# A change to a kernel

A Trainium2 kernel in raw Bass. Each change is traced through the code before it is run; then its result is given, and at the end why.

## The inputs

From the reference program:

~~~python
D_MODEL = 1024
BATCH = 1
SEQ = 512
DEPTH = 1
N_MIXERS = 2
N_HYENA_LAYERS = (DEPTH + N_MIXERS - 1) // N_MIXERS
N_NA_LAYERS = DEPTH // N_MIXERS
GRID_W = 64
RMS_EPS = 1e-6
HY_SHORT_CONV = 3
HY_EMB_DIM = 33
HY_N_BANDS = (HY_EMB_DIM - 1) // 2
HY_FILTER_WIDTH = 64
HY_FAST_DECAY_PCT = 0.3
HY_SLOW_DECAY_PCT = 1.5
HY_DECAY_TARGET = 1e-2
NA_HEADS = 16
NA_HEAD_DIM = D_MODEL // NA_HEADS
NA_KH = 8
NA_KW = 16
FFN_HIDDEN = -(-8 * D_MODEL // (3 * 256)) * 256
DEPTH_2 = 2
CHUNK = 64
N_MEM = 256
A_GROUPS = 4
A_GROUP_DIM = 128
A_WIDTH = A_GROUPS * A_GROUP_DIM
A_BLOCK = 128
FOX_HEADS = 8
FOX_HEAD_DIM = 64
FOX_WIDTH = FOX_HEADS * FOX_HEAD_DIM
Q_BLOCK = 128
POOL_WINDOWS = (2, 4, 8, 16)
POOL_GROUP_DIM = 128
POOL_WIDTH = len(POOL_WINDOWS) * POOL_GROUP_DIM
CONV_WIDTH = 512
CONV_K = 3
MIX_WIDTH = 1024
EVEN_IN = 2 * A_WIDTH + 3 * FOX_WIDTH + FOX_HEADS
ODD_IN = POOL_WIDTH + 3 * CONV_WIDTH
XA_HEADS = 4
XA_HEAD_DIM = 128
XA_WIDTH = XA_HEADS * XA_HEAD_DIM
def setup_inputs(seed=0):
    out = dict(first_inputs(seed))
    for name, value in second_inputs(seed + 1).items():
        if name != "x":
            out[name + "_2"] = value
    return out
def setup_inputs(seed=0):
    import zlib
    import numpy as np
    out = dict(_drawn_inputs(seed))
    spreads = {}
    factors = {'norm_ffn': 2.74,
     'hy_f_b1': 8.0,
     'hy_f_b2': 8.0,
     'hy_f_b3': 8.0,
     'hy_f_freq': 8.0,
     'g_xa_2': 8.0,
     'g_mem_2': 5.503,
     'xa_gq_2': 8.0,
     'xa_gk_2': 8.0,
     'e_g_qn_2': 6.017,
     'e_g_kn_2': 5.236,
     'o_s_pool_2': 2.932}
    for name, (base, spread) in spreads.items():
        noise = np.random.default_rng([zlib.crc32(name.encode()), seed]).standard_normal(out[name].shape)
        drawn = base * np.exp(spread * noise) if base else spread * noise
        out[name] = __import__('jax').numpy.asarray(drawn.astype(out[name].dtype))
    for name, factor in factors.items():
        out[name] = (out[name] * factor).astype(out[name].dtype)
    return out
~~~

## The kernel

This version passes the check below. Parts that the changes do not touch are left out, as marked.

~~~python
import math
from contextlib import ExitStack, contextmanager
import numpy as np
import concourse.bass as bass
from concourse import mybir
P = 128
T = 512
D = 1024
KT = D // P
TT = T // P
FF = -(-(8 * D) // (3 * 256)) * 256
FT = FF // P
M = 256
BLK = 2048
HALF_BLK = BLK // 2
BLK_HALVES = (slice(0, HALF_BLK), slice(HALF_BLK, BLK))
EPS = 1e-6
NEG = -1e30
HEADS, HD = 8, 64
XH, XD = 4, 128
CH = 64
MIXED_AT = 58 * 1024
# ... lines 23 to 25 left out
HALF = D // 2
# ... lines 27 to 101 left out
    def __init__(self, sem, step=1):
        self.sem, self.step, self.n, self.i, self.per = sem, step, 0, None, 0
    def value(self, back=0):
        v = self.step * (self.n - back)
        return v if self.i is None else self.i * (self.step * self.per) + v
    def next(self, k=1):
        self.n += k
        return self.value()
# ... lines 110 to 119 left out
def build(nc, ins, out):
    F32, F32R, I32 = mybir.dt.float32, mybir.dt.float32r, mybir.dt.int32
    ALU = mybir.AluOpType
    ACT = mybir.ActivationFunctionType
    AX = mybir.AxisListType
# ... lines 125 to 139 left out
    small = at("small", [P, 136])
# ... lines 141 to 158 left out
    def c(name, n, lo=0):
        return ca[:, CA[name] + lo:CA[name] + lo + n]
    def par(name, k=0, rows=P):
# ... lines 162 to 170 left out
    put, _ = area()
# ... lines 172 to 182 left out
    e_hi = put("e_hi", [P, TT, HALF], F32R)
    e_lo = put("e_lo", [P, TT, HALF], F32R)
    o_hi = put("o_hi", [P, TT, HALF], F32R)
    o_lo = put("o_lo", [P, TT, HALF], F32R)
# ... lines 187 to 193 left out
    late_h, _ = area(h3_at)
# ... lines 195 to 197 left out
    padded, _ = area(tmp_at)
    zbuf = [padded(f"zpad{j}", [P, T + 2]) for j in range(2)]
    tap_abs = tmp[3:5]
    net, _ = area(zpad_at)
# ... lines 202 to 209 left out
    eo = at("eo", [P, 2, TT, HALF], offset=x_at)
# ... lines 211 to 214 left out
    e_hi, e_lo, o_hi, o_lo = [[first, at(f"{name}1", [P, TT, HALF], F32R, offset=a_at + 4 * TT * HALF * i)]
                              for i, (name, first) in enumerate((("e_hi", e_hi), ("e_lo", e_lo), ("o_hi", o_hi), ("o_lo", o_lo)))]
    for half, start in enumerate((eo_at, a_at)):
# ... lines 218 to 221 left out
    put, _ = area()
# ... lines 223 to 227 left out
    late, _ = area()
# ... lines 229 to 235 left out
    late, _ = area(v_at)
# ... lines 237 to 245 left out
    late, _ = area(pos[0] + 8192)
# ... lines 247 to 249 left out
    late, _ = area(pos[0] + 16384 + 8192)
# ... lines 251 to 253 left out
    late, _ = area(tmp_at)
# ... lines 255 to 259 left out
    late, _ = area(a_at)
# ... lines 261 to 273 left out
    m_hi = put("m_hi", [P, KT, M], F32R)
    m_lo = put("m_lo", [P, KT, M], F32R)
# ... lines 276 to 278 left out
    xv_hi = put("xv_hi", [P, 2, T], F32R)
    xv_lo = put("xv_lo", [P, 2, T], F32R)
# ... lines 281 to 285 left out
    xpt_hi = [put(f"xpt_hi{i}", [P, 2, T], F32R) for i in range(2)]
    xpt_lo = [put(f"xpt_lo{i}", [P, 2, T], F32R) for i in range(2)]
    sq_xq = at("sq_xq", [P, XH, T], offset=xpt_at)
    late_x, _ = area(mem_at)
    xo_hi = late_x("xo_hi", [P, XH, T], F32R)
    xo_lo = late_x("xo_lo", [P, XH, T], F32R)
    put, _ = area()
# ... lines 293 to 297 left out
    put, _ = area(region + MIXED_AT)
# ... lines 299 to 302 left out
    aux = ctx.enter_context(nc.psum_tensor("aux", [P, 4, 512], F32))
    def sem(name):
        return ctx.enter_context(nc.semaphore(name))
# ... lines 306 to 309 left out
    w_passed = sem("w_passed")
    acc_ready = sem("acc_ready")
    acc_free = sem("acc_free")
    aux_ready = sem("aux_ready")
    aux_free = sem("aux_free")
    act_input = sem("act_input")
    act_result = sem("act_result")
    act_step = sem("act_step")
# ... lines 318 to 323 stand in the diff
    y_hi_ready = sem("y_hi_ready")
    y_lo_ready = sem("y_lo_ready")
# ... lines 326 to 334 left out
    in_even, in_pool = sem("in_even"), sem("in_pool")
    in_x_again = sem("in_x_again")
# ... lines 337 to 342 stand in the diff
    CROSS_BLOCKS = [FOX_BLOCK + 2, FOX_BLOCK + 2 + 8 + FT + 12 + 8 + 4]
    n_blocks = [0]
    block_outs = []
    mark, acc_mark = {}, {}
# ... lines 347 to 373 left out
    def _(pe):
        lo_seen, acc_freed, aux_freed = Count(w_lo_ready), Count(acc_free), Count(aux_free)
        inputs, squares, scaled = Count(pe_input), Count(sq_ready), Count(probs_scaled)
        n_acc, n_aux, scores = [0], [0], [0]
        def block_done(outs):
            block_outs.append(outs + scores[0] if outs else 0)
            if outs:
                scores[0] = 0
        def open_acc(name=None):
            acc_mark[name] = n_acc[0]
            if n_acc[0] >= 4:
                pe.wait_ge(acc_free, acc_freed.next())
            n_acc[0] += 1
            return acc[:, (n_acc[0] - 1) % 4, :]
        def open_aux(name=None):
            if n_aux[0] >= 4:
                pe.wait_ge(aux_free, aux_freed.next())
            mark[name] = n_aux[0]
            n_aux[0] += 1
            return aux[:, (n_aux[0] - 1) % 4, :]
        def aux_result(name):
            pe.wait_ge(aux_free, mark[name] + 1)
        def operand(k=1):
            pe.wait_ge(pe_input, inputs.next(k))
        def second_half():
            pe.wait_ge(w_lo_ready, lo_seen.next())
        def block_in(k, width, whole=False):
            pe.wait_ge(w_lo_ready, lo_seen.next(2 if whole else 1))
            s = len(block_outs) % 2
            return [w[s][:, 0:k * width].rearrange("p (k c) -> p k c", k=k) for w in (w_hi, w_lo)]
        def exact(o, l_hi, l_lo, r_hi, r_lo, start, stop):
            nc.tensor.matmul(o, l_hi, r_hi, start=start, stop=False)
            nc.tensor.matmul(o, l_hi, r_lo, start=False, stop=False)
            return nc.tensor.matmul(o, l_lo, r_hi, start=False, stop=stop)
        def acc_result(name):
            pe.wait_ge(acc_free, acc_mark[name] + 1)
        def wide_block(r_hi, r_lo, kt=KT, outs=2, between=None, wait_from=KT, n=T, rows=P, name=None,
                       inside=None, each=None, low_from=KT):
            wh, wl = block_in(kt, rows * outs, whole=kt * rows * outs <= HALF_BLK)
            for o in range(outs):
                bank = open_acc((name, o))
                for k in range(kt):
# ... lines 416 to 425 left out
                    cs = slice(o * rows, (o + 1) * rows)
# ... lines 427 to 432 left out
        def token_blocks(l_hi, l_lo, tiles, name=None, between=None, inside=None):
            banks = []
            for b in range(2):
                wh, wl = block_in(4, 512)
                for t in range(tiles):
                    if inside and (b, t) == (0, 2):
                        inside()
                    if b == 0:
                        banks.append(open_acc((name, t)))
                    for k in range(4):
                        if t == 0 and k == 2:
                            second_half()
                        ts = slice(t * P, (t + 1) * P)
                        last = exact(banks[t], l_hi[:, 4 * b + k, ts], l_lo[:, 4 * b + k, ts], wh[:, k, :], wl[:, k, :],
                                     b == 0 and k == 0, b == 1 and k == 3)
                    if b == 1:
                        last.then_inc(acc_ready, 1)
                if b == 0:
                    last.then_inc(w_passed, 1)
                block_done(tiles if b else 0)
                if between and b == 0:
                    between()
        def stats(sums=sumsq, wait=True):
# ... lines 456 to 459 left out
        def stats_columns(*sums):
# ... lines 461 to 465 left out
            last.then_inc(aux_ready, 1)
        def transposes(name, parts, in_acc=False):
# ... lines 468 to 471 left out
            last.then_inc(acc_ready if in_acc else aux_ready, 1)
        def plain(name, l, r, rows=P, n=T):
            bank = open_aux(name)
            nc.tensor.matmul(bank[0:rows, 0:n], l, r, start=True, stop=True).then_inc(aux_ready, 1)
# ... lines 476 to 485 left out
        def layer(j):
            if j:
                pe.wait_ge(sine_ready, j)
            plain(("layer", j), (fw1, fw2, fw3)[j][:, :], (hbuf if j else feat)[:, :], rows=64)
# ... lines 490 to 504 left out
        def taps(half, n):
# ... lines 506 to 509 left out
            for r in range(2):
                bank = open_aux(("taps", half, n, r))
                if last_taps and r:
                    for j in range(2):
                        open_aux(("spare", j))
                nc.tensor.matmul(bank, h3[:, n * P:(n + 1) * P], f_wout[:, r, :], start=True, stop=True)\
                    .then_inc(aux_ready, 3 if last_taps and r else 1)
        def x_stats():
            parameters()
# ... lines 519 to 529 stand in the diff
                transposes(("s", half, t), [s_t[:, 4 * half + ct, 256 * j:256 * (j + 1)]
                                            .rearrange("c (n two) -> c two n", two=2)[:, par, :] for ct in range(4)],
                           in_acc=in_acc)
        def tap_norms():
            pe.wait_ge(tap_sum, 2 * TT)
            for j in range(3):
                open_aux(("no norm", j))
            bank = open_aux("norms")
            for h, sums in enumerate((sumsq, sq)):
                for ct in range(4):
# ... lines 540 to 547 stand in the diff
                        r_hi, r_lo = [tile[half] for tile in ((e_hi, e_lo), (o_hi, o_lo))[trig]]
                    else:
                        r_hi, r_lo = s_hi[half], s_lo[half]
                    bank = open_acc(name) if in_acc else open_aux(name)
                    cs = slice(256 * trig + P * f, 256 * trig + P * (f + 1))
                    for n in (2 * par, 2 * par + 1):
                        last = exact(bank, fwd_hi[:, n, cs], fwd_lo[:, n, cs], r_hi[:, n, :], r_lo[:, n, :],
                                     n == 2 * par, n == 2 * par + 1)
                    last.then_inc(acc_ready if in_acc else aux_ready, 1)
        def inverse(half, in_acc):
            banks = [open_acc(("y", half, ct)) if in_acc else open_aux(("y", half, ct)) for ct in range(4)]
            for j in range(2):
                pe.wait_ge(y_lo_ready, 2 * (2 * half + j + 1))
                for ct in range(4):
                    cs = slice(ct * P, (ct + 1) * P)
# ... lines 563 to 567 left out
                    if j == 1:
                        last.then_inc(acc_ready if in_acc else aux_ready, 1)
        pe.wait_ge(acc_free, 12)
        signal(0, False)
        fwd_hi, fwd_lo = block_in(TT, 512, whole=True)
        pe.wait_ge(eo_ready, 2 * TT)
# ... lines 574 to 585 stand in the diff
        forward("G", 1, 1, True)
        forward("S", 1, 1, True)
        block_done(24)
        pe.wait_ge(in_x_again, 16)
        for k in range(KT):
            transposes(("x again", k), [x_again[:, t, k * P:(k + 1) * P] for t in range(TT)])
# ... lines 592 to 597 left out
        def out_transposes(k, first):
            pe.wait_ge(acc_free, first + k + 1)
            transposes(("out", k), [x[:, k, t * P:(t + 1) * P] for t in range(TT)])
        def swiglu(last=False):
            wide_block(a_hi, a_lo, inside=stats, wait_from=0)
# ... lines 603 to 609 left out
            for pair in range(4):
                banks = []
                for k0, k1 in DOWN:
                    wh, wl = block_in(k1 - k0, 256)
                    for o in range(2):
                        if k0 == 0:
                            banks.append(open_acc())
                        cs = slice(o * P, (o + 1) * P)
# ... lines 618 to 629 left out
                    if k1 != FT:
                        mm.then_inc(w_passed, 1)
# ... lines 632 to 638 left out
        def even_sums():
            pe.wait_ge(acc_free, n_acc[0] - 2)
# ... lines 641 to 660 left out
        wide_block(a_hi, a_lo, inside=even_sums, wait_from=0)
        wide_block(a_hi, a_lo, between=even_roots)
        pe.wait_ge(in_even, 16 * 4)
        transposes("w_sp", [w_sp[:, g, :] for g in range(4)])
        token_blocks(a_hi, a_lo, TT, name="g")
        wh, wl = block_in(KT, 8, whole=True)
        bank = open_acc("f")
# ... lines 668 to 672 left out
        token_blocks(a_hi, a_lo, TT, name="q", inside=gmlps)
# ... lines 674 to 677 left out
        token_blocks(a_hi, a_lo, TT, name="k", between=lambda: head_transposes("q", q_raw))
        token_blocks(a_hi, a_lo, TT, name="v", between=lambda: head_transposes("k", k_raw))
# ... lines 680 to 682 left out
        def mixed_values(p):
# ... lines 684 to 687 left out
            for i in range(2):
                hi, lo = [pt[i][p % len(pt[i])] for pt in (pt_hi, pt_lo)]
                kts = 2 + 2 * i
                for kt in range(kts):
                    qs = slice(P if kt == kts - 1 else 0, 2 * P)
                    out_cs = slice(2 * P * i + qs.start, 2 * P * (i + 1))
                    for j in range(2):
                        cs = slice(HD * j, HD * j + P)
# ... lines 696 to 698 left out
        for what, p, qt in FOX_PE:
# ... lines 700 to 726 left out
        wh, wl = block_in(KT, 256)
        banks = [open_acc(("mixed", o)) for o in range(2)]
        for o in range(2):
            cs = slice(o * P, (o + 1) * P)
# ... lines 731 to 739 left out
        for o in range(2):
            cs, k = slice(o * P, (o + 1) * P), KT - 1
            exact(banks[o], wh[:, k, cs], wl[:, k, cs], ye_hi[:, k, :], ye_lo[:, k, :], False, True).then_inc(acc_ready, 1)
        block_done(2)
        memory_transposes(0)
        for _ in range(3):
            wide_block(ye_hi, ye_lo)
        def cross(layer):
# ... lines 748 to 751 left out
            def query_columns(first):
                bank = open_aux("query_columns")
                for i in range(2):
                    pe.wait_ge(sq_ready, squares.next())
                    for t in range(TT):
                        last = nc.tensor.matmul(bank[:, TT * i + t:TT * i + t + 1], sq_xq[:, first + i, t * P:(t + 1) * P],
                                                ones[:, 0:1], start=True, stop=True)
                if first == 0:
# ... lines 760 to 769 stand in the diff
                        qs = slice((2 * j + e) * P, (2 * j + e + 1) * P)
                        last = exact(bank[:, e * M:(e + 1) * M], xq_hi[:, h, qs], xq_lo[:, h, qs],
                                     xk_hi[:, h, :], xk_lo[:, h, :], True, True)
                    last.then_inc(acc_ready, 1)
# ... lines 774 to 776 left out
                    transposes(("turned", layer, h, j),
                               [xp[h % 3][:, 2 * j + e, m * P:(m + 1) * P] for m in range(2) for e in range(2)])
# ... lines 779 to 785 stand in the diff
                    last = exact(bank, xv_hi[:, m, hs], xv_lo[:, m, hs], xpt_hi[h % 2][:, m, :], xpt_lo[h % 2][:, m, :],
                                 m == 0, m == 1)
                last.then_inc(aux_ready, 1)
            aux_result(("mem", layer, 3))
            token_blocks(m_hi, m_lo, 2, name=("key", layer))
            wide_block(a_hi, a_lo, wait_from=0, name=("query", layer, 0))
            key_transposes()
            wide_block(a_hi, a_lo, name=("query", layer, 1), inside=lambda: query_columns(0))
# ... lines 794 to 824 stand in the diff
        swiglu()
        wide_block(a_hi, a_lo, inside=stats, wait_from=0)
        wide_block(a_hi, a_lo)
# ... lines 828 to 840 left out
        swiglu(last=True)
    @block.vector
    def _(dve):
        V = nc.vector
        acc_done, acc_read = Count(acc_ready), Count(acc_free)
        aux_done, aux_read = Count(aux_ready), Count(aux_free)
# ... lines 847 to 850 left out
        newest = [steps]
        def settle():
            if newest[0].n:
                dve.wait_ge(newest[0].sem, newest[0].value())
# ... lines 855 to 858 left out
        def step(ins):
            signal_with(ins, steps)
            settle()
        def for_act(ins):
            signal_with(ins, to_act)
        def for_pe(ins):
            signal_with(ins, to_pe)
        def acted(k=1):
            dve.wait_ge(act_result, from_act.next(k))
        def take_acc():
            settle()
            dve.wait_ge(acc_ready, acc_done.next())
            n_acc[0] += 1
            return acc[:, (n_acc[0] - 1) % 4, :]
        def free_acc(ins, again=False):
            signal_with(ins, acc_read)
            if again:
                settle()
        def take_aux():
            settle()
            dve.wait_ge(aux_ready, aux_done.next())
            n_aux[0] += 1
            return aux[:, (n_aux[0] - 1) % 4, :]
        def free_aux(ins, again=False):
            signal_with(ins, aux_read)
            if again:
                settle()
# ... lines 886 to 900 left out
        def root(dst, src, n, scratch, psum=True, last=step, eps=EPS):
            for j, ins in enumerate(inverse_root(dst, src, n, scratch, psum, eps)):
                (last if j == 2 else step)(ins)
# ... lines 904 to 906 left out
        def halve(hi, lo, src, last=for_pe):
# ... lines 908 to 919 left out
        def add_square(k, sums, square, last=None):
# ... lines 921 to 925 left out
        def residual(next_gain, after_second=None):
            add = lambda k, bank: V.tensor_tensor(x[:, k, :], x[:, k, :], bank, ALU.add)
            normed_sum(add, next_gain, after_second)
        def normed_sum(add, next_gain, after_second=None):
# ... lines 930 to 1022 left out
        def signal(half, in_acc):
            banks = take_four(in_acc)
            acted()
            free_four(V.tensor_tensor(s_lo[half][:, :, :], banks[:, :, :], s_hi[half][:, :, :].bitcast(F32), ALU.subtract),
                      in_acc)
# ... lines 1028 to 1034 left out
        def signal_sums(in_acc, last=for_act):
# ... lines 1036 to 1045 left out
        def products(half, f, in_acc, inside=None):
            banks = acc if in_acc else aux
            raw = y_raw[half]
            if (half, f) != (0, 0):
                dve.wait_ge(g_summed, 2 * half + f)
            for sign in range(2):
                if sign and inside:
                    inside()
                b = 2 * sign
                g = g_pm[:, f, sign, :, :]
                step(V.tensor_tensor(prod[:, :, :], both(banks[:, b:b + 1, :]), g, ALU.mult))
                step(V.tensor_tensor(banks[:, b:b + 2, :], both(banks[:, b + 1:b + 2, :]), g, ALU.mult))
                re, im = (prod[:, 0, :], prod[:, 1, :]) if sign else (banks[:, 1, :], banks[:, 0, :])
                V.tensor_tensor(re, prod[:, 0, :], banks[:, b + 1, :], ALU.subtract)
                step(V.tensor_tensor(im, prod[:, 1, :], banks[:, b, :], ALU.add))
            if f == 0:
                dve.wait_ge(acc_ready, acc_mark[("G", half, 1, 3)] + 1)
            V.tensor_tensor(raw[:, f, :], banks[:, 1, :], prod[:, 0, :], ALU.add)
            for_act(V.tensor_tensor(raw[:, 2 + f, :], banks[:, 0, :], prod[:, 1, :], ALU.add))
            V.tensor_tensor(raw[:, 4 + f, :], banks[:, 1, :], prod[:, 0, :], ALU.subtract)
            free_four(V.tensor_tensor(raw[:, 6 + f, :], banks[:, 0, :], prod[:, 1, :], ALU.subtract), in_acc)
        def by_parity(ap):
            return ap.rearrange("p (n two) -> p two n", two=2)
        def gated(half, ct, in_acc):
# ... lines 1070 to 1072 left out
            (free_acc if in_acc else free_aux)(V.tensor_tensor(by_parity(s_t[:, k, :]), bank, by_parity(x0[:, k, :]), ALU.mult))
        def gated_low(half, ct):
            k = 4 * half + ct
            acted()
            halve(c_hi[:, k, :], c_lo[:, k, :], s_t[:, k, :])
        signal(0, False)
# ... lines 1079 to 1087 stand in the diff
        signal_sums(False)
        products(1, 0, False)
        sums_elsewhere(True)
        signal_sums(True, last=step)
        products(1, 1, True)
# ... lines 1093 to 1096 left out
        for ct in range(1, 4):
            gated(0, ct, False)
            gated_low(0, ct - 1)
# ... lines 1100 to 1105 stand in the diff
            for j in range(2):
                free_acc(V.tensor_tensor(tmp[j][:, :], take_acc(), rstd[:, :], ALU.mult))
            for j in range(2):
                acted()
                free_acc(V.tensor_tensor(tmp[2 + j][:, :], take_acc(), rstd[:, :], ALU.mult), again=True)
# ... lines 1111 to 1138 left out
        sums, s12, rcol, eps_of = small[:, 52:60], small[:, 48:52], small[:, 40:44], small[:, 76:80]
# ... lines 1140 to 1143 left out
        for j, ins in enumerate(newton(small[:, 40:48], small[:, 60:68], small[:, 68:76])):
# ... lines 1145 to 1157 left out
        for t in range(TT):
            acted()
            step(V.tensor_reduce(row_small[:, 4 * t:4 * t + 4], tmp[t][:, :].rearrange("p (g c) -> p g c", g=4),
                                 axis=AX.X, op=ALU.add))
# ... lines 1162 to 1169 left out
        ins = V.tensor_tensor(gate[:, :], f_bank[0:8, :], rstd[0:8, :], ALU.mult)
        ins.then_inc(acc_free, 2)
        acc_read.next(2)
        newest[0] = acc_read
# ... lines 1174 to 1193 left out
        def by_head(ap):
            return ap.rearrange("p (h d) -> p h d", h=HEADS)
# ... lines 1196 to 1250 left out
        for what, p, qt in FOX_DVE + [("O", PAIRS - 1, 0)]:
            n = P * (qt + 1)
            if what == "S":
# ... lines 1254 to 1257 left out
                for_act(V.tensor_reduce(small[:, 8 + 2 * qt:10 + 2 * qt], acc[:, b:b + 2, 0:n], axis=AX.X, op=ALU.max,
                                        negate=True))
            elif what == "R":
                dve.wait_ge(acc_free, exp_done[p, qt])
# ... lines 1262 to 1287 left out
        def cross(layer):
            key_gain, rk, rq = small[:, 1:2], small[:, 32:40], small[:, 96:112]
# ... lines 1290 to 1299 left out
            for m in range(2):
                scale = small[:, 32 + 4 * m:36 + 4 * m].rearrange("p (h one) -> p h one", one=1).to_broadcast([P, XH, P])
# ... lines 1302 to 1308 left out
            for m in range(2):
                bank = take_aux()
                acted()
                ms = slice(m * P, (m + 1) * P)
                free_aux(V.scalar_tensor_tensor(xk_lo[:, :, ms], heads(bank), key_gain, xk_hi[:, :, ms].bitcast(F32),
                                                ALU.mult, ALU.subtract))
# ... lines 1315 to 1337 stand in the diff
                i = 4 * (h % 3)
                signal_with(V.reciprocal(small[:, 76 + i:80 + i], small[:, 8 + i:12 + i]), inverted)
            def turned_low(h):
                for j in range(2):
# ... lines 1342 to 1349 stand in the diff
                halve(xo_hi[:, h, :], xo_lo[:, h, :], bank, last=free_aux)
            columns(0)
            query_low(3)
# ... lines 1353 to 1369 stand in the diff
            turned_low(2)
            mixed_low(1)
# ... lines 1372 to 1442 left out
    def _(act):
        S = nc.scalar
        evac, results, steps, inputs = Count(acc_free), Count(act_result), Count(act_step), Count(act_input)
# ... lines 1446 to 1462 left out
        def result(ins):
            ins.then_inc(act_result, 1)
        def step(ins):
            ins.then_inc(act_step, 1)
            act.wait_ge(act_step, steps.next())
# ... lines 1468 to 1492 left out
        for k in range(KT):
# ... lines 1494 to 1500 left out
            if k == 0:
                act.wait_ge(aux_free, n)
# ... lines 1503 to 1512 left out
        def even_odd_hi(half, n):
            S.activation(e_hi[half][:, n, :], eo[:, 0, n, :], ACT.Copy)
            S.activation(o_hi[half][:, n, :], eo[:, 1, n, :], ACT.Copy).then_inc(eo_hi_ready, 1)
        def tap_halves(half, n):
# ... lines 1517 to 1521 left out
            S.activation(tap_abs[1][:, :], aux[:, last % 4, :], ACT.Abs)                .then_inc(aux_free, 4 if (half, n) == (1, TT - 1) else 2)
# ... lines 1523 to 1545 left out
        def banks_of(name):
# ... lines 1547 to 1549 left out
            act.wait_ge(aux_ready, mark[name] + 1)
            return aux
        def freed(name):
            if name in acc_mark:
                act.wait_ge(acc_free, acc_mark[name] + 1)
            else:
                act.wait_ge(aux_free, mark[name] + 1)
# ... lines 1557 to 1563 stand in the diff
                k = 4 * half + ct
                S.activation(s_t[:, k, :], s_t[:, k, :], ACT.Copy, scale=par("hy_skip", k))
        def odd_copy(what, half, f):
            banks = banks_of((what, half, f, 3))
            result(S.activation(odd_part[:, :, :], banks[:, 2:4, :], ACT.Copy))
        def filter_copy(half, f, in_acc):
# ... lines 1570 to 1572 left out
            S.activation(odd_part[:, :, :], banks[:, 2:4, :], ACT.Copy).then_inc(acc_free if in_acc else aux_free, 4)
        def spectrum_high(half, f):
            given()
            for odd in range(2):
# ... lines 1577 to 1579 left out
                S.activation(y_hi[half][:, ts, :], y_raw[half][:, ts, :], ACT.Copy).then_inc(y_hi_ready, 1)
        def gated_high(half, ct):
# ... lines 1582 to 1584 left out
            result(ins_) if half == 0 else ins_.then_inc(c_hi_ready, 1)
        signal(0)
        even_odd_hi(1, 0)
        even_odd_hi(1, 1)
        odd_copy("G", 0, 0)
        even_odd_hi(1, 2)
# ... lines 1591 to 1599 stand in the diff
        odd_copy("S", 0, 1)
        act.dma_start(x_again[:, :, :], ins["x"][0].rearrange("(t p) d -> p t d", p=P)).then_inc(in_x_again, 16)
# ... lines 1602 to 1608 left out
        for k in range(KT):
            n = mark[("x again", k)]
            act.wait_ge(aux_ready, n + 1)
            S.activation(x[:, k, :], aux[:, n % 4, :], ACT.Copy).then_inc(aux_free, 1)
# ... lines 1613 to 1615 left out
        for half in range(2):
# ... lines 1617 to 1662 left out
        for i, scale in ((0, 0.0), (1, 1.0), (2, 0.0)):
# ... lines 1664 to 1718 left out
        for t in range(TT):
            n = acc_mark[("v", t)]
            act.wait_ge(acc_ready, n + 1)
            for j in range(2):
                ins_ = S.activation(one_of_pair(v_hi, t, j), by_pair(acc[:, n % 4, :])[:, :, j, :], ACT.Copy,
                                    scale=small[:, 40 + t:41 + t])
# ... lines 1725 to 1727 left out
        for what, p, qt in FOX_PE + [("O", PAIRS - 1, 0)]:
            n = P * (qt + 1)
            if what == "S":
                given()
                for j in range(2):
# ... lines 1733 to 1735 left out
                    S.activation(prob_e[j][qt][:, :], bank, ACT.Exp, bias=small[:, 8 + i:9 + i],
                                 accum_out=small[:, 16 + i:17 + i]).then_inc(acc_free, 1)
            elif what == "T":
                for j in range(1 if qt < 2 else 2):
                    m = mark[("T", p, qt, j)]
                    act.wait_ge(aux_ready, m + 1)
                    result(S.activation(turned(pt_hi, p, qt, j), from_bank(aux[:, m % 4, :], qt), ACT.Copy))
            else:
                m = mark[("O", p)]
                act.wait_ge(aux_ready, m + 1)
# ... lines 1746 to 1748 left out
        def memory(layer):
# ... lines 1750 to 1754 left out
            for j in range(4):
                n = mark[("mem", layer, j)]
                act.wait_ge(aux_ready, n + 1)
                for e in range(2):
                    k = 2 * j + e
                    ins_ = S.activation(m_hi[:, k, :], aux[:, n % 4, e * M:(e + 1) * M], ACT.Copy,
                                        scale=par("g_mem_2", 8 * layer + k))
# ... lines 1762 to 1764 left out
        def cross(layer):
            def acc_bank(name):
                n = acc_mark[name]
                act.wait_ge(acc_ready, n + 1)
                return acc[:, n % 4, :]
            def aux_bank(name):
                n = mark[name]
                act.wait_ge(aux_ready, n + 1)
                return aux[:, n % 4, :]
            def query(i):
# ... lines 1775 to 1785 stand in the diff
                                            scale=small[:, 96 + c:97 + c], bias=small[:, 88 + 2 * i + e:89 + 2 * i + e],
                                            accum_out=small[:, s:s + 1])
                    ins_.then_inc(acc_free, 1)
# ... lines 1789 to 1801 left out
            for m in range(2):
                bank = aux_bank(("key", layer, m))
                result(S.activation(xk_hi[:, :, m * P:(m + 1) * P], bank.rearrange("p (h c) -> p h c", h=XH), ACT.Copy,
                                    scale=small[:, 1:2]))
            query(2)
            query(3)
            exponentials(0)
# ... lines 1809 to 1819 stand in the diff
            mixed_high(1)
            turned_high(3)
# ... lines 1822 to 1828 stand in the diff
        act.dma_start(w_pool[:, :, :], ins["o_w_pool_2"][0].rearrange("g c d -> c g d")).then_inc(in_pool, 16)
        split_next()
        split_next()
        evac.next(4)
        for j in range(2):
# ... lines 1834 to 1836 left out
            if j == 0:
                for g in range(4):
                    n = mark[("pool", g)]
                    act.wait_ge(aux_ready, n + 1)
# ... lines 1841 to 1853 left out
    def _(pool):
# ... lines 1855 to 1862 left out
        def add_taps(half, n):
            pool.wait_ge(aux_free, mark[("taps", half, n, 1)] + 1)
            sums = (sumsq, sq)[half]
            if n == 0:
                nc.gpsimd.tensor_tensor(sums[:, :], tap_abs[0][:, :], tap_abs[1][:, :], ALU.add).then_inc(tap_sum, 1)
            else:
                nc.gpsimd.tensor_tensor(sums[:, :], sums[:, :], tap_abs[0][:, :], ALU.add).then_inc(pool_step, 1)
                pool.wait_ge(pool_step, steps.next())
                nc.gpsimd.tensor_tensor(sums[:, :], sums[:, :], tap_abs[1][:, :], ALU.add).then_inc(tap_sum, 1)
        def even_odd_lo(half, n):
            pool.wait_ge(eo_hi_ready, eo_seen.next())
            for hi, lo, j in ((e_hi, e_lo, 0), (o_hi, o_lo, 1)):
                nc.gpsimd.tensor_tensor(lo[half][:, n, :], eo[:, j, n, :], hi[half][:, n, :].bitcast(F32), ALU.subtract)\
                    .then_inc(eo_ready, 1)
# ... lines 1877 to 1886 left out
        def spectrum_low(half, f):
            for odd in range(2):
                ts = slice(4 * odd + f, 4 * odd + 4, 2)
                pool.wait_ge(y_hi_ready, y_seen.next())
                nc.gpsimd.tensor_tensor(y_lo[half][:, ts, :], y_raw[half][:, ts, :], y_hi[half][:, ts, :].bitcast(F32),
                                        ALU.subtract).then_inc(y_lo_ready, 1)
        def filter_sums(half, f, freed, marks):
            pool.wait_ge(freed, marks[("G", half, f, 3)] + 1)
            nc.gpsimd.tensor_tensor(g_pm[:, f, 1, :, :], g_pm[:, f, 0, :, :], odd_part[:, :, :], ALU.subtract)
# ... lines 1896 to 1902 stand in the diff
        filter_sums(1, 0, aux_free, mark)
        spectrum_low(0, 1)
        filter_sums(1, 1, acc_free, acc_mark)
# ... lines 1906 to 1908 left out
        for ct in range(4):
            k = 4 + ct
            pool.wait_ge(c_hi_ready, ct + 1)
            nc.gpsimd.tensor_tensor(c_lo[:, k, :], s_t[:, k, :], c_hi[:, k, :].bitcast(F32), ALU.subtract).then_inc(c_lo_ready, 1)
# ... lines 1913 to 1937 left out
        first = FOX_BLOCK
# ... lines 1939 to 1949 left out
    def _(sp):
# ... lines 1951 to 2037 left out
    arrays, ins = {}, {}
# ... lines 2039 to 2041 left out
        ins[name] = nc.dram_tensor(f"in_{name}", a.shape, _mybir.dt.from_np(a.dtype), kind="ExternalInput").ap()
# ... lines 2043 to 2046 left out
~~~

## The check

Each version is built for the chip and then run in the instruction-level simulator with its race detector on. The run must end, and the outputs must be finite and agree with the reference within bounds. A version can fail by a data race, a semaphore race, a deadlock, NaN or inf, wrong values, a read of memory that it has not written, or a refusal by the build. The simulator fills memory that was never written with NaN and refuses most reads of bytes that still belong to an earlier tile.

## Change 1, to the kernel above

~~~diff
--- before.py
+++ after.py
@@ -318,6 +318,7 @@
     sine_ready = sem("sine_ready")
     z_ready, eo_formed, g_summed = sem("z_ready"), sem("eo_formed"), sem("g_summed")
     c_hi_ready, c_lo_ready = sem("c_hi_ready"), sem("c_lo_ready")
+    late_eo_ready = sem("late_eo_ready")
     tap_sum = sem("tap_sum")
     eo_hi_ready = sem("eo_hi_ready")
     eo_ready = sem("eo_ready")
@@ -337,6 +338,7 @@
     in_mem = [sem(f"in_mem{n}") for n in range(2)]
     g_scaled, raw_scaled = sem("g_scaled"), sem("raw_scaled")
     sums_inverted, probs_scaled = sem("sums_inverted"), sem("probs_scaled")
+    values_ready = sem("values_ready")
     DOWN = [(0, 8), (8, 15), (15, 22)]
     assert DOWN[-1][1] == FT
     FOX_BLOCK = 18 + FT + 12 + 11 + 2
@@ -519,11 +521,13 @@
             aux_result(("x", KT - 1))
             stats(wait=False)
         for b in range(12):
-            between = {0: x_stats, 1: lambda: layer(1), 2: lambda: layer(2)}.get(b)
+            between = {0: x_stats, 1: lambda: layer(1)}.get(b)
             each = (lambda k: x_transposes(k + 3) if k + 3 < KT else None) if b == 0 else None
             if b - 1 in TAPS_AFTER:
                 between = lambda b=b: taps(*TAPS_AFTER[b - 1])
             wide_block(a_hi, a_lo, between=between, wait_from=0 if b == 0 else KT, each=each)
+            if b == 2:
+                layer(2)
         def signal(half, in_acc):
             for t in range(TT):
                 par, j = t // 2, t % 2
@@ -540,8 +544,10 @@
                     last = nc.tensor.matmul(bank[:, 4 * h + ct:4 * h + ct + 1], sums[:, ct * P:(ct + 1) * P], ones[:, 0:1],
                                             start=True, stop=True)
             last.then_inc(aux_ready, 4)
-        def forward(what, half, f, in_acc):
+        def forward(what, half, f, in_acc, middle=None):
             for par in range(2):
+                if par and middle:
+                    middle()
                 for trig in range(2):
                     name = (what, half, f, 2 * par + trig)
                     if what == "G":
@@ -574,12 +580,12 @@
         forward("G", 0, 0, True)
         tap_norms()
         aux_result(("s", 0, TT - 1))
-        forward("S", 0, 0, False)
+        pe.wait_ge(acc_free, 24)
+        forward("S", 0, 0, False, middle=lambda: signal(1, True))
         forward("G", 0, 1, True)
-        pe.wait_ge(acc_free, 24)
-        signal(1, True)
         forward("S", 0, 1, True)
-        pe.wait_ge(eo_ready, 4 * TT)
+        pe.wait_ge(eo_ready, 3 * TT)
+        pe.wait_ge(late_eo_ready, TT)
         forward("G", 1, 0, False)
         acc_result(("s", 1, TT - 1))
         forward("S", 1, 0, False)
@@ -760,10 +766,10 @@
                     for t in range(TT):
                         last = nc.tensor.matmul(bank[:, 8 + t:9 + t], sumsq[:, t * P:(t + 1) * P], ones[:, 0:1],
                                                 start=True, stop=True)
-                last.then_inc(aux_ready, 1)
-            def scores_of(h):
+                last.then_inc(aux_ready, 1 if first == 0 else 3)
+            def scores_of(h, parts=(0, 1)):
                 acc_result((("query", layer, h // 2), h % 2))
-                for j in range(2):
+                for j in parts:
                     bank = open_acc(("cross", layer, h, j))
                     scores[0] += 1
                     for e in range(2):
@@ -779,7 +785,7 @@
             def mix(h):
                 aux_result(("turned", layer, h, 1))
                 if h == 0:
-                    acc_result((("value", layer), 1))
+                    aux_result(("value", layer, 1))
                 hs = slice(h * P, (h + 1) * P)
                 bank = open_aux(("mixed", layer, h))
                 for m in range(2):
@@ -794,31 +800,52 @@
             aux_result(("key", layer, 1))
             scores_of(0)
             scores_of(1)
-            token_blocks(m_hi, m_lo, 2, name=("value", layer), between=lambda: query_columns(2))
+            query_columns(2)
+            value_banks = [open_aux(("value", layer, m)) for m in range(2)]
+            def values(b):
+                wh, wl = block_in(4, 512)
+                for m in range(2):
+                    ms = slice(m * P, (m + 1) * P)
+                    for k in range(4):
+                        if m == 0 and k == 2:
+                            second_half()
+                        last = exact(value_banks[m], m_hi[:, 4 * b + k, ms], m_lo[:, 4 * b + k, ms], wh[:, k, :], wl[:, k, :],
+                                     b == 0 and k == 0, b == 1 and k == 3)
+                    if b == 1:
+                        last.then_inc(values_ready, 1)
+                return last
+            values(0).then_inc(w_passed, 1)
+            block_done(0)
+            scores_of(2)
             turn(0)
-            scores_of(2)
+            scores_of(3, (0,))
+            values(1)
+            scores_of(3, (1,))
+            block_outs.append(scores[0])
+            scores[0] = 0
             turn(1)
-            scores_of(3)
             mix(0)
             turn(2)
             mix(1)
             turn(3)
             wh, wl = block_in(4, 4 * P)
             banks = [open_acc(("crossed", o)) for o in range(4)]
-            def crossed(k):
+            def crossed(k, outs):
                 aux_result(("mixed", layer, k))
-                for o in range(4):
+                for o in outs:
                     cs = slice(o * P, (o + 1) * P)
                     last = exact(banks[o], wh[:, k, cs], wl[:, k, cs], xo_hi[:, k, :], xo_lo[:, k, :], k == 0, k == 3)
                     if k == 3:
                         last.then_inc(acc_ready, 1)
-            crossed(0)
+            crossed(0, range(4))
             mix(2)
-            crossed(1)
+            crossed(1, (0, 1))
             mix(3)
+            crossed(1, (2, 3))
             second_half()
-            crossed(2)
-            crossed(3)
+            for outs in ((0, 1), (2, 3)):
+                crossed(2, outs)
+                crossed(3, outs)
             block_done(4)
             wide_block(xo_hi, xo_lo, kt=4, outs=4)
         cross(0)
@@ -1079,9 +1106,15 @@
         norms = take_four(False)[:, 3, 0:8]
         free_four(V.reciprocal(small[:, 32:40], norms), False)
         filter_sums(0, True)
+        for n in (2, 3):
+            dve.wait_ge(eo_hi_ready, TT + n + 1)
+            for hi, lo, j in ((e_hi, e_lo, 0), (o_hi, o_lo, 1)):
+                V.tensor_tensor(lo[1][:, n, :], eo[:, j, n, :], hi[1][:, n, :].bitcast(F32), ALU.subtract)\
+                    .then_inc(late_eo_ready, 1)
+        signal(1, True)
         signal_sums(False)
         sums_elsewhere(True)
-        products(0, 0, False, inside=lambda: signal(1, True))
+        products(0, 0, False)
         signal_sums(True)
         products(0, 1, True)
         sums_elsewhere(False)
@@ -1100,6 +1133,7 @@
         gated_low(0, 3)
         for ct in range(4):
             gated(1, ct, True)
+        acted(4)
         normed_sum(lambda k, bank: V.scalar_tensor_tensor(x[:, k, :], bank, par("hy_b_out", k), x[:, k, :], ALU.add, ALU.add),
                    lambda k: ("norm_ffn", k))
         def hidden_pair(first):
@@ -1315,23 +1349,34 @@
             query_low(2)
             def columns(first):
                 bank = take_aux()
+                eps, cs = small[:, 72:76], slice(4 * first, 4 * first + 8)
                 if first == 0:
-                    step(V.tensor_scalar(small[:, 72:76], bank[:, 8:12], EPS / D, EPS * EPS, ALU.mult, ALU.add))
-                cs = slice(4 * first, 4 * first + 8)
-                sums = small[:, 112:128][:, cs]
-                free_aux(V.scalar_tensor_tensor(sums.rearrange("p (h t) -> p h t", h=2),
-                                                bank[:, 0:8].rearrange("p (h t) -> p h t", h=2), 1.0 / XD,
-                                                small[:, 72:76].rearrange("p (one t) -> p one t", one=1)
-                                                .to_broadcast([P, 2, TT]), ALU.mult, ALU.add), again=True)
-                root(rq[:, cs], sums, 1, (small[:, 40:48], small[:, 48:56]), psum=False, eps=0.0)
+                    step(V.tensor_scalar(eps, bank[:, 8:12], 0.5 * EPS / D, 0.5 * EPS * EPS, ALU.mult, ALU.add))
+                by_head = lambda ap: ap.rearrange("p (h t) -> p h t", h=2)
+                half, t, y = bank[:, 16:24], bank[:, 24:32], rq[:, cs]
+                step(V.scalar_tensor_tensor(by_head(half), by_head(bank[:, 0:8]), 0.5 / XD,
+                                            eps.rearrange("p (one t) -> p one t", one=1).to_broadcast([P, 2, TT]),
+                                            ALU.mult, ALU.add))
+                step(V.tensor_scalar(y.bitcast(I32), half.bitcast(I32), -0.5, float(0x5F3759DF - (1 << 22) - (1 << 31)),
+                                     ALU.mult, ALU.add))
+                for n_step in range(3):
+                    step(V.tensor_tensor(t, half, y, ALU.mult))
+                    step(V.tensor_tensor(t, t, y, ALU.mult))
+                    ins = V.scalar_tensor_tensor(y, t, 1.5, y, ALU.subtract, ALU.mult)
+                    (free_aux if n_step == 2 else step)(ins)
+                settle()
             exp_done = {}
-            def scores_of(h):
-                for j in range(2):
+            def scores_of(h, parts=(0, 1)):
+                for j in parts:
                     i = (2 * h + j) % 4
                     bank = take_acc()
                     most, shift = small[:, 128 + 2 * i:130 + 2 * i], small[:, 88 + 2 * i:90 + 2 * i]
-                    step(V.tensor_reduce(most, bank.rearrange("p (e m) -> p e m", e=2), axis=AX.X, op=ALU.max, negate=True))
-                    for_act(V.tensor_tensor(shift, most, small[:, 96 + 4 * h + 2 * j:98 + 4 * h + 2 * j], ALU.mult))
+                    largest = V.tensor_reduce(most, bank.rearrange("p (e m) -> p e m", e=2), axis=AX.X, op=ALU.max, negate=True)
+                    if h < 2:
+                        step(largest)
+                        for_act(V.tensor_tensor(shift, most, small[:, 96 + 4 * h + 2 * j:98 + 4 * h + 2 * j], ALU.mult))
+                    else:
+                        for_act(largest)
                     exp_done[h] = acc_read.next()
             def inverse(h):
                 dve.wait_ge(acc_free, exp_done[h])
@@ -1342,8 +1387,19 @@
                     bank = take_aux()
                     acted()
                     js = slice(j * M, (j + 1) * M)
-                    free_aux(V.tensor_tensor(xpt_lo[h % 2][:, :, js], bank.rearrange("p (m q) -> p m q", m=2),
-                                             xpt_hi[h % 2][:, :, js].bitcast(F32), ALU.subtract))
+                    ins = V.tensor_tensor(xpt_lo[h % 2][:, :, js], bank.rearrange("p (m q) -> p m q", m=2),
+                                          xpt_hi[h % 2][:, :, js].bitcast(F32), ALU.subtract)
+                    step(ins) if h == 0 else free_aux(ins)
+            def value_low(m):
+                acted()
+                ins = V.scalar_tensor_tensor(xv_lo[:, m, :], value_banks[m], small[:, 20 + m:21 + m],
+                                             xv_hi[:, m, :].bitcast(F32), ALU.mult, ALU.subtract)
+                if m == 0:
+                    free_aux(ins)
+                else:
+                    ins.then_inc(aux_free, 3)
+                    aux_read.next(3)
+                    newest[0] = aux_read
             def mixed_low(h):
                 bank = take_aux()
                 acted()
@@ -1353,17 +1409,16 @@
             scores_of(0)
             scores_of(1)
             inverse(0)
+            columns(2)
+            value_banks = [take_aux() for _ in range(2)]
             inverse(1)
-            columns(2)
-            for m in range(2):
-                bank = take_acc()
-                acted()
-                free_acc(V.scalar_tensor_tensor(xv_lo[:, m, :], bank, small[:, 20 + m:21 + m], xv_hi[:, m, :].bitcast(F32),
-                                                ALU.mult, ALU.subtract))
             scores_of(2)
-            scores_of(3)
+            scores_of(3, (0,))
             inverse(2)
             turned_low(0)
+            value_low(0)
+            value_low(1)
+            scores_of(3, (1,))
             inverse(3)
             turned_low(1)
             mixed_low(0)
@@ -1557,7 +1612,8 @@
         def signal(half):
             banks = banks_of(("s", half, TT - 1))
             if half:
-                act.wait_ge(eo_ready, 4 * TT)
+                act.wait_ge(eo_ready, 3 * TT)
+                act.wait_ge(late_eo_ready, TT)
             result(S.activation(s_hi[half][:, :, :], banks[:, :, :], ACT.Copy))
         def skips(half):
             for ct in range(4):
@@ -1591,9 +1647,9 @@
         even_odd_hi(1, 3)
         skips(0)
         freed(("G", 0, 0, 3))
+        signal(1)
         odd_copy("S", 0, 0)
         filter_copy(0, 1, True)
-        signal(1)
         skips(1)
         spectrum_high(0, 0)
         act.wait_ge(g_summed, 1)
@@ -1775,11 +1831,17 @@
                 bank = acc_bank((("query", layer, i // 2), i % 2))
                 S.activation(sq_xq[:, i, :], bank, ACT.Square).then_inc(sq_ready, 1)
                 result(S.activation(xq_hi[:, i, :], bank, ACT.Copy))
-            def exponentials(h):
-                for j in range(2):
+            def exponentials(h, parts=(0, 1)):
+                for j in parts:
                     given()
                     i = (2 * h + j) % 4
                     bank = acc_bank(("cross", layer, h, j))
+                    if h >= 2:
+                        for e in range(2):
+                            c, m = 4 * h + 2 * j + e, 2 * i + e
+                            shifted = S.activation(small[:, 88 + m:89 + m], small[:, 128 + m:129 + m], ACT.Copy,
+                                                   scale=small[:, 96 + c:97 + c])
+                        step(shifted)
                     for e in range(2):
                         c, s = 4 * h + 2 * j + e, 8 + 4 * (h % 3) + 2 * j + e
                         ins_ = S.activation(xp[h % 3][:, 2 * j + e, :], bank[:, e * M:(e + 1) * M], ACT.Exp,
@@ -1809,11 +1871,14 @@
             split_next()
             exponentials(1)
             split_next()
-            for m in range(2):
-                result(S.activation(xv_hi[:, m, :], acc_bank((("value", layer), m)), ACT.Copy, scale=small[:, 20 + m:21 + m]))
             exponentials(2)
             turned_high(0)
-            exponentials(3)
+            exponentials(3, (0,))
+            for m in range(2):
+                act.wait_ge(values_ready, 2 * layer + m + 1)
+                result(S.activation(xv_hi[:, m, :], aux[:, mark[("value", layer, m)] % 4, :], ACT.Copy,
+                                    scale=small[:, 20 + m:21 + m]))
+            exponentials(3, (1,))
             turned_high(1)
             mixed_high(0)
             turned_high(2)
@@ -1822,7 +1887,7 @@
             split_next()
             mixed_high(2)
             mixed_high(3)
-            evac.next(16)
+            evac.next(14)
             residual(lambda k: ("g_ffn_2", 8 * layer + k), blocks=2, per=4)
         cross(0)
         swiglu(lambda k: new_x(k, par("g_mix_2", 8 + k)))
@@ -1896,7 +1961,7 @@
             nc.gpsimd.tensor_tensor(g_pm[:, f, 0, :, :], g_pm[:, f, 0, :, :], odd_part[:, :, :], ALU.add)\
                 .then_inc(g_summed, 1)
         y_seen = Count(y_hi_ready)
-        for n in range(TT):
+        for n in range(2):
             even_odd_lo(1, n)
         filter_sums(0, 1, acc_free, acc_mark)
         spectrum_low(0, 0)
~~~

### Trace

1. The diff in order.
 - New semaphores `late_eo_ready` and `values_ready`.
 - PE: `layer(2)` moves behind block 2. `forward` gains `middle`, and `signal(1, True)` moves inside S(0,0). The `eo_ready` target becomes 3*TT plus `late_eo_ready` TT.
 - PE cross: value products move to two aux banks, `query_columns(2)` increments by 3, scores split by part, `crossed` split by outs.
 - DVE: low halves of e/o half 1, n = 2, 3; `signal(1, True)` moved up; `acted(4)` before `normed_sum`; new Newton in `columns`; `largest` handed to ACT for h >= 2; `turned_low`, `value_low`.
 - ACT: `signal(1)` earlier, shift computed for h >= 2, values read from aux, `evac.next(14)`. Pool: two of four `even_odd_lo(1, n)`.

2. Do the e/o counts close? Pool gives 2 per n: half 0 gives 8, half 1 now gives 4, so 12 = 3*TT. DVE gives 2*2 = 4 = TT. DVE waits `eo_hi_ready` for 4+2+1 = 7 and 8, which ACT's `even_odd_hi(1, 2)` and `(1, 3)` supply before `freed(("G", 0, 0, 3))`. Both inputs are SBUF fp32 and the output is SBUF F32R. The three waits on PE and ACT are met.

3. Acc ring in the convolution. Twelve wide blocks open 0..23. G00 takes 24..27, signal(1) 28..31, G01 32..35, S01 36..39. DVE frees G00 in `filter_sums(0, True)`, then `signal(1, True)`, then `sums_elsewhere(True)`, the same order. PE's first half of S00 needs nothing from signal(1), and ACT does `signal(1)` before `odd_copy("S", 0, 0)`, so `acted()` in `signal` and in `signal_sums` meet the right results. No cycle.

4. `layer(2)` runs after block 2's matmuls instead of in its `between` slot. `TAPS_AFTER` is not printed, but the taps read h3, which comes from the third layer. Nothing printed contradicts the order.

5. Cross, aux ring. Let query_columns(2) have index c; values are c+1, c+2, turned(0) c+3, c+4.
 - aux_ready reaches c+3 with the increment of 3, so DVE's three `take_aux` pass; turned(0,0) gives c+4, which is mark+1.
 - aux_free: columns c+1, value_low(0) c+2, value_low(1) +3 gives c+5.
 - turn(1) opens c+5 (needs c+2) and c+6 (needs c+3, only met at c+5), after both banks were read. mix(0) waits c+5 and c+3. Closed by `ins.then_inc(aux_free, 3)` behind the `step`s of turned_low(0).

6. Value groups: start in `values(0)`, stop in `values(1)`. The Trainium skill's PSUM page says `first_mm` clears a whole bank per quadrant; between the two halves only banks of c+3, c+4 and acc banks are written. `values_ready` targets are 1, 2 then 3, 4. ACT results run turned(0) x2, values x2, turned(1); DVE's `acted` calls run the same.

7. Blocks: value 0 adds 0 with `w_passed`; value 1 adds 8 scores. Its last matmul precedes `scores_of(3, (1,))` on PE, so the eighth score vouches for it. ACT's next slot reuse of that kind comes after `exponentials(3, (1,))`. Acc total is 2+4+8 = 14, matching `evac.next(14)`.

8. Newton. half = x/2, so -0.5*bits(x) = -0.5*bits(half) - 2^22. Subtracting 2^31 sets the sign; near x = 1 the integer is about -1.08e9, within int32. `(t - 1.5)*y` flips sign three times: -, +, -, +. Positive at the end, with error about 1e-10 before rounding. Each instruction has one PSUM tensor input (`bank`, `half` or `t`), so the one-PSUM-input limit holds; writes are 4-byte. Columns 16..31 are private.

9. ACT shift: columns 128..135 are inside [P, 136]. `step(shifted)` waits on the second of two activations of an in-order engine before Exp reads the bias. rq for h >= 2 is written by `columns(2)`, which settles before `scores_of(2)`. xp[0] is rewritten by h = 3 only after acc_ready of a matmul behind turn(0).

10. `crossed`: start at k == 0, stop at k == 3 for each of the four banks; increments come in order 0, 1, 2, 3; k = 2, 3 follow `second_half()`. Sound.

11. `acted(4)` before `normed_sum`. `acted` is `dve.wait_ge(act_result, from_act.next(k))`, so it demands four more ACT results at this point. Who gives them? Printed ACT results in the convolution: `signal` 2, `odd_copy("G", 0, 0)` 1, `odd_copy("S", ...)` for its parts, and `gated_high` for half 0, 4: `result(ins_) if half == 0 else ins_.then_inc(c_hi_ready, 1)`. DVE consumers: two `signal`, `filter_sums`, the `signal_sums`, and four `gated_low`. The half 0 four are already spent by `gated_low(0, 0..3)`. For half 1 ACT raises `c_hi_ready`, consumed by Pool, not `act_result`. `skips` and the x-again copies raise no result (`aux_free` only).

12. Could a changed ACT line supply four? The diff adds no `result(` in the convolution; `signal(1)` only moves. Could the older DVE have been four behind? Then `hidden_pair`'s `acted()` before using tmp would pass four results early, a race the passing version does not show. So DVE's target is R+4 while R results exist.

13. Could ACT run ahead? The next results belong to work on the output projection's sum, which DVE has yet to form in `normed_sum`; DVE stands before its first `take_acc`, so banks are not freed and PE stops after four. ACT's lines 1617 to 1662 are left out, so whether some independent result follows is not shown; even four such would be consumed twice, leaving the count four ahead and a later wait unmet.

14. Weighing: the e/o split, aux ring, Newton and crossed changes close. The unmatched `acted(4)` is met on every schedule, in the first mixer. Forecast: DVE waits on `act_result` for increments that nobody gives, and the run deadlocks. The remaining doubt lies in the omitted ACT lines.

Verdict before the run: it deadlocks (chance of passing: 22 in 100).

### Result

The version deadlocked.

~~~text
DeadlockException: Deadlock detected!
simulate(): machine quiescent with 10 timeline(s) still parked — deadlock:
  Core 0: ACT waits for DVE, DVE waits for ACT.
  The program has branches, so an instruction said to be still to come may never run.
  Core 0: ACT is stuck at I-10281 (Activation, kernel.py:1531): act_input (Sem110) is 7 and must be >= 8. DVE I-7836 (TensorScalarPtr, kernel.py:1137) would add 1, but comes 1 instruction after I-7835, where DVE is stuck; 101 more instructions would add to it.
  Core 0: DVE is stuck at I-7835 (EventSemaphore, just before kernel.py:1137): act_result (Sem111) is 51 and must be >= 55. ACT I-10281 (Activation, kernel.py:1531) would add 1, but ACT is stuck at it; 254 more instructions would add to it.
  Core 0: PE is stuck at I-1558 (EventSemaphore, just before kernel.py:407): w_lo_ready (Sem104) is 32 and must be >= 33. PL I-11630 (TensorTensor, kernel.py:1926) would add 1, but PL is stuck at it; 29 more instructions would add to it.
  Core 0: SP is stuck at I-11884 (DMACopy, kernel.py:2024): w_lo_ready (Sem104) is 32 and must be >= 34. PL I-11630 (TensorTensor, kernel.py:1926) would add 1, b
~~~

## Trying a fix

Step 11 found it: `acted(4)` is DVE's I-7835, with `act_result` 51 against 55. ACT's I-10281 needs `act_input` 8 from `normed_sum` at line 1137, just behind that wait. No half 1 result was added, so the unmatched wait must go. The message is cut at SP.

~~~diff
--- before.py
+++ after.py
@@ -1134,5 +1134,4 @@
         for ct in range(4):
             gated(1, ct, True)
-        acted(4)
         normed_sum(lambda k, bank: V.scalar_tensor_tensor(x[:, k, :], bank, par("hy_b_out", k), x[:, k, :], ALU.add, ALU.add),
                    lambda k: ("norm_ffn", k))
~~~

Without the wait, DVE reaches line 1137 and supplies the eighth `act_input`; its result count stays at 51, level with ACT. Half 1 still passes through `c_hi_ready` to Pool. The remaining risk lies in what never ran: the aux increments of three, the 14 of `evac`, and the new Newton steps in `columns`. Steps 5 to 10 found these closed, though left-out lines such as `split_next` could hide a second fault. Chance of passing: 85 in 100.

The patched version passed the check.

The pass confirms that `acted(4)` was the only fault this check met once the rest of the change was in. The patch cures the fault: the wait had no results to count, and deleting it loosens no needed order and gives up only that line. The try's numbers hold. The change's other hunks passed together, none tested alone, and the patched version was not run on a chip.

## Why change 1 failed

The rule that decides the case is in the code: a counted wait needs increments that can come before it, and the waiting engine must not itself hold back the one that gives them.

Before the change nothing stood between the last `gated(1, ct, True)` and `normed_sum`, so DVE's `from_act` target kept step with ACT's results. The high halves of half 1 were, and still are, ordered for Pool's read of them by `pool.wait_ge(c_hi_ready, ct + 1)`; DVE had nothing to wait for there.

A chip would be harmed too (not run): the Trainium skill's page on hangs lists unsatisfiable semaphore waits as a cause.

The trace in hindsight. The forecast was right, by the right cause; steps 11 and 12 decided it. Step 2's "The three waits on PE and ACT are met" miscounts: the diff gives each of the two engines one wait on `eo_ready` for `3 * TT` and one on `late_eo_ready` for `TT`, four in all, and the step's counts meet all four. Step 13's "so banks are not freed and PE stops after four" is not refuted, but the wait that holds PE in the message is `w_lo_ready`, not `acc_free`, and the message does not say how many banks PE had filled. Step 13 also left open whether unseen ACT lines supply a result; the message settles that, since ACT's next increment waits for DVE's `act_input` increment. The patched version keeps the e/o split, the aux ring with `ins.then_inc(aux_free, 3)`, the Newton steps and the split `crossed`, so the closings of steps 2 to 10 on these are borne out by the simulator only.

To carry over. When a counted wait such as `acted(4)` is added, list the increments on that semaphore and their existing consumers up to that point; producers that signal another semaphore, here `c_hi_ready`, do not count.
